# A change to a kernel

A Trainium2 kernel in raw Bass. Each change is traced through the code before it is run; then its result is given, and at the end why.

## The inputs

From the reference program:

~~~python
D_MODEL = 1024
BATCH = 1
SEQ = 256
DEPTH = 2
CHUNK = 64
N_A_LAYERS = DEPTH // 2
N_B_LAYERS = DEPTH - N_A_LAYERS
A_HEADS = 8
A_KEY_DIM = 128
A_VAL_DIM = D_MODEL // A_HEADS
A_FORGET_DIM = A_HEADS * A_KEY_DIM
A_IN_DIM = 2 * A_FORGET_DIM + 2 * D_MODEL
B_HEADS = 16
B_HEAD_DIM = D_MODEL // B_HEADS
B_DIM = B_HEADS * B_HEAD_DIM
B_PAST_CHUNKS = 8
B_BAND = (B_PAST_CHUNKS + 1) * CHUNK
REL_CLIP = 256
N_REL = REL_CLIP + CHUNK
FFN_DIM = -(-8 * D_MODEL // (3 * 256)) * 256
NORM_EPS = 1e-6
N_MOD = 6
MASK_VALUE = -1e30
MIN_FORGET = 1e-30
DEPTH_2 = 1
MEM_LEN = 256
EPS = 1e-6
HEAD_DIM = 64
ATTN_WIDTH = D_MODEL // 2
ATTN_Q_HEADS = ATTN_WIDTH // HEAD_DIM
ATTN_KV_HEADS = 2
ATTN_REP = ATTN_Q_HEADS // ATTN_KV_HEADS
KV_WIDTH = ATTN_KV_HEADS * HEAD_DIM
WINDOW = 128
ATTN_BLOCK = 128
SGU_WIDTH = D_MODEL - ATTN_WIDTH
SGU_GROUP_DIM = 64
SGU_GROUPS = SGU_WIDTH // SGU_GROUP_DIM
SGU_CHUNK = 128
IN_WIDTH = ATTN_WIDTH + 2 * KV_WIDTH + 2 * SGU_WIDTH
X_HEADS = 4
def setup_inputs(seed=0):
    out = dict(first_inputs(seed))
    for name, value in second_inputs(seed + 1).items():
        if name != "x":
            out[name + "_2"] = value
    return out
def setup_inputs(seed=0):
    import zlib
    import numpy as np
    out = dict(_drawn_inputs(seed))
    spreads = {}
    factors = {'norm_mix': 2.833,
     'a_out_norm': 3.177,
     'kv_norm': 8.0,
     'q_norm_2': 2.971,
     'attn_sinks_2': 3.686,
     'sgu_norm_2': 5.084,
     'norm_cross_2': 8.0,
     'norm_mem_2': 6.437,
     'cq_norm_2': 8.0,
     'ck_norm_2': 8.0,
     'norm_ffn_2': 8.0}
    for name, (base, spread) in spreads.items():
        noise = np.random.default_rng([zlib.crc32(name.encode()), seed]).standard_normal(out[name].shape)
        drawn = base * np.exp(spread * noise) if base else spread * noise
        out[name] = __import__('jax').numpy.asarray(drawn.astype(out[name].dtype))
    for name, factor in factors.items():
        out[name] = (out[name] * factor).astype(out[name].dtype)
    return out
~~~

## The kernel

This version passes the check below. Parts that the changes do not touch are left out, as marked.

~~~python
from contextlib import ExitStack
import concourse.bass as bass
from concourse import mybir
P = 128
ALU = mybir.AluOpType
ACT = mybir.ActivationFunctionType
F32 = mybir.dt.float32
F32R = mybir.dt.float32r
I32 = mybir.dt.int32
U8 = mybir.dt.uint8
AX = mybir.AxisListType.X
D = 1024
DC = D // P
T = 256
TB = T // P
FFN = 2816
FFI = FFN // 256
# ... lines 18 to 47 left out
def plan():
    slots, pieces, jobs = [], [], {}
# ... lines 50 to 54 left out
    def gemv(name, matrix, n):
        jobs[name] = [slot("gemv", matrix, 256 * i) for i in range(n)]
    def piece(s, half, job, engine=None):
        p = {"w": len(pieces), "slot": s["n"], "half": half, "engine": engine}
        if engine:
            if half == 0:
# ... lines 61 to 70 left out
    def linear(job, matrix, first, n, engine):
        for i in range(n):
            s = slot("lin", matrix, first + 256 * i)
            for half in range(2):
                piece(s, half, job, engine)
    done = [0]
    def ffn(layer, with_gemv):
        for i in range(FFI + 1):
            if i < FFI:
                for part, engine in (("gate", "act"), ("up", "dve")):
                    s = slot("lin", f"ffn_in{layer}", 256 * i + (FFN if part == "up" else 0))
                    for half in range(2):
                        piece(s, half, f"{part}{layer}_{i}", engine)
            if i > 0:
                s = slot("out", f"ffn_out{layer}", 256 * (i - 1))
                for half in range(2):
                    piece(s, half, f"down{layer}_{i - 1}")
            if with_gemv:
                jobs[f"gemv_ffn{i}"] = []
                for _ in range(3 if i < 8 else 2):
                    matrix, at = ("modkv", 256 * done[0]) if done[0] < 8 else ("mod1", 256 * (done[0] - 8))
                    jobs[f"gemv_ffn{i}"].append(slot("gemv", matrix, at))
                    done[0] += 1
    gemv("gemv_first", "mod0", 8)
    linear("zf", "a_in", D, 4, "act")
    linear("q", "a_in", 0, 4, "act")
    for r in range(8):
        part, first = ("v", 2 * D) if r < 4 else ("g", 3 * D)
        linear(part + str(r), "a_in", first + 256 * (r % 4), 1, "act")
        gemv(f"gemv_round{r}", "mod0", 2)
        for k, s in enumerate(jobs[f"gemv_round{r}"]):
# ... lines 102 to 105 left out
    linear("kv_v", "kv", D, 4, "act")
# ... lines 107 to 116 left out
def two_blocks(nc, x, c, mod_w, mod_b, norm_mix, norm_ffn, ffn_w_in, ffn_w_out, a_w_in, a_w_out, a_lb,
# ... lines 118 to 122 left out
    slots, pieces, jobs = plan()
# ... lines 124 to 128 left out
    for s in slots:
        if s["kind"] == "gemv":
            gemv_of[s["n"]] = len(gemv_of)
    NG = len(gemv_of)
    with ExitStack() as ctx:
        def sb(name, shape, dt=F32):
            return ctx.enter_context(nc.sbuf_tensor(name, shape, dt))
        def sem(name):
            return ctx.enter_context(nc.semaphore(name))
        ARENA = RING * SLOT + 19968
        arena = sb("arena", [P, ARENA])
        def part(at, *shape, base=RING * SLOT, rows=P):
            n = 1
            for k in shape:
                n *= k
            assert base + at + n <= ARENA
            flat = arena[0:rows, base + at:base + at + n]
            if len(shape) == 1:
                return flat
            names = "abcd"[:len(shape)]
            return flat.rearrange(f"p ({' '.join(names)}) -> p {' '.join(names)}",
                                  **{k: v for k, v in zip(names, shape)})
        ring = [arena[:, SLOT * n:SLOT * (n + 1)] for n in range(RING)]
        with ExitStack() as linear_only:
            wsplit = linear_only.enter_context(
                nc.sbuf_tensor("wsplit", [P, NBUF, 2, 1024], F32R))
            u = linear_only.enter_context(
                nc.sbuf_tensor("u", [P, 2, DC, T], F32R))
        late = sb("late", [P, RING * SLOT])
        hid = sb("hid", [P, 2, 2, 2, T], F32R)
        h = sb("h", [P, DC, T])
        sq = sb("sq", [P, DC, T])
        vec1 = sb("vec1", [P, 112])
        vec2 = sb("vec2", [P, ROWS2])
        ident = sb("ident", [P, P])
# ... lines 164 to 174 left out
        FP, GS, qA, kA, qd, kd = (part(2048 * i, HA, T) for i in range(6))
        vA = part(12288, TB, D)
        gA = part(14336, HA, T)
        attA = part(16384, HA, 3, P)
        silu_g = part(0, 2, 2, T)
        hidden = part(1024, 2, 2, T)
        qB, kB = part(0, DC, T), part(2048, DC, T)
        vB = part(4096, TB, D)
# ... lines 183 to 186 left out
        k_raw = part(1024, T)
        qW = part(1280, 4, T)
        kW = part(2304, T)
        vW = part(2560, TB, P)
        uW = part(2816, 4, T)
# ... lines 192 to 195 left out
        mix = part(7936, DC, T)
# ... lines 197 to 201 left out
        kX = part(15872, DC, T)
        vX = part(17920, TB, D)
        qX = part(4096, DC, T)
        mem_tok, memT = part(15872, TB, D), part(17920, DC, T)
        x_tok = part(0, TB, D)
        c_row = part(2304, P, rows=DC)
        rows1, rows2 = part(2048, P), part(2176, P)
        ps = ctx.enter_context(nc.psum_tensor("ps", [P, 8, 512], F32))
        lin = [ps[:, n, :].rearrange("p (c t) -> p c t", c=2) for n in range(2)]
        acc = ps[:, 2:6, :].rearrange("p b (c t) -> p (b c) t", t=T)
# ... lines 212 to 218 left out
        piece_done = sem("piece_done")
# ... lines 220 to 234 left out
        bc_done = sem("bc_done")
        scaled = sem("scaled")
        u_hi, u_lo = sem("u_hi"), sem("u_lo")
        x_ss = sem("x_ss")
        block = ctx.enter_context(nc.Block())
        def slot_use(n):
            return 16 * (n // RING + 1)
        def slot_src(s):
            w = matrices[s["matrix"]]
            if s["kind"] == "out":
                return w[s["at"]:s["at"] + 256, :].rearrange("(k p) n -> p k n", p=P)
            return w.rearrange("(k p) n -> p k n", p=P)[:, :, s["at"]:s["at"] + 256]
        def slot_dst(s):
            return ring[s["n"] % RING].rearrange("p (k n) -> p k n", k=2 if s["kind"] == "out" else DC)
        def piece_src(p):
            s = slots[p["slot"]]
            if s["kind"] == "out":
                return slot_dst(s)[:, :, 512 * p["half"]:512 * (p["half"] + 1)]
            return slot_dst(s)[:, :, P * p["half"]:P * (p["half"] + 1)]
        def piece_buf(p, lo):
            b = wsplit[:, p["w"] % NBUF, lo, :]
            return b.rearrange("p (k n) -> p k n", k=2 if slots[p["slot"]]["kind"] == "out" else DC)
        def wait_out(eng, p):
            eng.wait_ge(lin_out[p["engine"]], p["turn"])
        STATS = {name: i for i, name in enumerate(
            ("mix0", "ffn0", "kv", "mem", "ffn1", "mix_2", "cross", "moe"))}
        OPERANDS = {name: i for i, name in enumerate(
            ("mix0", "ffn0", "kv", "mix1", "mem", "ffn1", "mix_2", "mixed", "cross"))}
        SCALED_BEFORE = {"ffn0": 1, "kv": 2, "mem": 4, "ffn1": 5, "mix_2": 6, "cross": 8, "moe": 9}
        SQ_FREE = {"mix0": [], "ffn0": [], "kv": [(u_lo, 16)], "mem": [(u_lo, 32)],
                   "ffn1": [(u_lo, 40), (x_ss, 1)], "mix_2": [(u_lo, 48)], "cross": [(u_lo, 64)],
                   "moe": [(u_lo, 72)]}
        ld_c = sem("ld_c")
# ... lines 268 to 273 stand in the diff
        a_dec = sem("a_dec")
        a_fg = sem("a_fg")
        a_mm = sem("a_mm")
        a_cp = sem("a_cp")
        a_x = sem("a_x")
        a_o = sem("a_o")
        a_sq = sem("a_sq")
        a_ss = sem("a_ss")
        a_var, a_std, a_rs = sem("a_var"), sem("a_std"), sem("a_rs")
        a_diag = sem("a_diag")
        a_bc = sem("a_bc")
        a_t = sem("a_t")
        a_og = sem("a_og")
        a_g = sem("a_g")
        a_hi, a_lo = sem("a_hi"), sem("a_lo")
        out_done = sem("out_done")
        LAST = {job: ps_[-1]["w"] for job, ps_ in jobs.items() if "w" in ps_[-1]}
        masks = sb("masks", [P, 8, P], U8)
        xor_i = part(12288, 3, P)
        def pairs(job):
            return [jobs[job][n:n + 2] for n in range(0, len(jobs[job]), 2)]
        def bank(pair):
            return lin[pair[0]["out"] % 2]
        LEVELS = [1, 2, 4, 8, 16, 32, 64]
        def halves(m, H, upper):
            v = m.rearrange("p h (b two j) -> p (h b) two j", two=2, j=H)
            return v[:, :, 1 if upper else 0, :]
        HEADS = [("B", n) for n in range(HB)] + [("W", n) for n in range(HW)] + [("X", n) for n in range(HX)]
        FIRST = {"B": 0, "W": HB, "X": HB + HW}
        COUNT = {"B": HB, "W": HW, "X": HX}
        at_s = sem("at_s")
        at_b = sem("at_b")
        at_e = sem("at_e")
# ... lines 307 to 366 left out
        kdup = part(15360, 2, T)
        gst = part(12040, 8)
        k_std = part(12288, T)
        half_std = part(0, 2, T)
        MIXED = (4, 5, 6, 7, 0, 1, 2, 3)
        x_rstd = part(12288, 4, T)
# ... lines 373 to 401 left out
        hn_tok = part(12288, TB, D)
        xe = part(14336, DC, 2 * CAP)
        tt = part(15360, 512)
        y_sb = part(15872, D)
# ... lines 406 to 425 left out
        def _(sp):
            sp.dma_start(x_tok, x[0].rearrange("(b p) d -> p b d", p=P)).then_inc(ld_x, 16)
            for s in slots:
                n = s["n"]
                if n >= RING:
                    old = slots[n - RING]
                    if old["kind"] == "gemv":
# ... lines 433 to 446 left out
            for n in range(3):
# ... lines 448 to 451 left out
                else:
                    sp.wait_ge(piece_done, LAST["co"] + 1)
# ... lines 454 to 474 left out
        def _(pool):
            pool.memset(ones[:], 1.0).then_inc(const_done, 1)
            pool.memset(ident[:], 0.0).then_inc(const_done, 1)
            pool.memset(cact[:], 0.0).then_inc(const_done, 1)
            pool.wait_ge(const_done, 3)
            pool.affine_select(out=ident[:], in_=ident[:], compare_op=ALU.not_equal, fill=1.0, base=0,
# ... lines 481 to 494 left out
            for r, n in enumerate((P, P, NREL - 2 * P)):
# ... lines 496 to 539 left out
        def _(act):
            split = [0]
            def hi_upto(w):
                while split[0] <= min(w, len(pieces) - 1):
                    p = pieces[split[0]]
                    act.wait_ge(slot_in[p["slot"] % RING], slot_use(p["slot"]))
                    if p["w"] >= NBUF:
                        act.wait_ge(piece_done, p["w"] - NBUF + 1)
                    act.activation(piece_buf(p, 0), piece_src(p), ACT.Copy).then_inc(hi_done, 1)
                    split[0] += 1
            def result(pair):
                for p in pair:
                    hi_upto(p["w"] + LOOKAHEAD)
                act.wait_ge(piece_done, pair[1]["w"] + 1)
            def gemv_rows(s):
                g = gemv_of[s["n"]]
                act.wait_ge(gemv_mm, g + 1)
                act.activation(gsb[:, g % 2, :], gps(g), ACT.Copy).then_inc(gemv_sb, 1)
            def root(name):
                act.wait_ge(sum_done, STATS[name] + 1)
                act.activation(stat[:, 2:4], stps[:, 0:2], ACT.Sqrt, scale=1.0 / D, bias=EPS).then_inc(std_done, 1)
# ... lines 561 to 572 left out
            def operand_hi(name, shift, after, order=range(DC)):
                i = OPERANDS[name]
                if after is not None:
                    act.wait_ge(piece_done, after + 1)
                for n, c_ in enumerate(order):
# ... lines 578 to 581 left out
            for i, (row, n, src) in enumerate(((0, 48, mod_b[0]), (48, 16, kv_mod_b), (64, 48, mod_b[1]))):
# ... lines 583 to 618 left out
            for n, pair in enumerate(pairs("zf")):
                result(pair)
                act.activation(kd[:, 2 * n:2 * n + 2, :], bank(pair), ACT.Sigmoid).then_inc(lin_out["act"], 1)
            for n, pair in enumerate(pairs("q")):
                result(pair)
                act.activation(qA[:, 2 * n:2 * n + 2, :], bank(pair), ACT.Silu).then_inc(lin_out["act"], 1)
            for r in range(8):
# ... lines 626 to 629 left out
                if r < 4:
                    act.activation(vA[:, :, 256 * n:256 * (n + 1)], bank(pair), ACT.Copy).then_inc(lin_out["act"], 1)
# ... lines 632 to 634 left out
            for b in range(2):
                act.wait_ge(a_mm, 4 * 8 + b + 1)
                act.activation(attA[:, 4 * b:4 * b + 4, 1, :],
                               ps[:, 2 + b, :].rearrange("p (h t) -> p h t", h=4), ACT.Copy).then_inc(a_x, 1)
            act.wait_ge(u_lo, 8)
            for n in range(4):
                act.wait_ge(a_o, 2 * n + 2)
                act.activation(sq[:, 2 * n:2 * n + 2, :], acc[:, 2 * n:2 * n + 2, :], ACT.Square).then_inc(a_sq, 1)
            for n in range(2):
                act.activation(qA[:, 4 * n:4 * n + 4, :], acc[:, 4 * n:4 * n + 4, :], ACT.Copy,
                               scale=vec("a_out_norm")).then_inc(a_og, 1)
            act.wait_ge(a_var, 1)
            act.activation(stat[:, 16:32], stat[:, 0:16], ACT.Sqrt).then_inc(a_std, 1)
            for b in range(2):
                act.wait_ge(a_g, b + 1)
                act.activation(u[:, 0, 4 * b:4 * b + 4, :], sq[:, 4 * b:4 * b + 4, :], ACT.Copy).then_inc(a_hi, 1)
            hi_upto(jobs["a_out"][0]["w"] + LOOKAHEAD)
            def ffn_act(layer, name, shift, before):
                squares(name, h, added(before), before)
                root(name)
                operand_hi(name, shift, LAST[before])
                for i in range(FFI):
                    fi = layer * FFI + i
                    pair = jobs[f"gate{layer}_{i}"]
                    result(pair)
                    if i >= 2:
                        wait_out(act, jobs[f"up{layer}_{i - 2}"][1])
                    act.activation(silu_g[:, i % 2, :, :], bank(pair), ACT.Silu).then_inc(lin_out["act"], 1)
                    for p in jobs[f"up{layer}_{i}"]:
                        hi_upto(p["w"] + LOOKAHEAD)
                    if i > 0:
                        for p in jobs[f"down{layer}_{i - 1}"]:
                            hi_upto(p["w"] + LOOKAHEAD - 1)
                    wait_out(act, jobs[f"up{layer}_{i}"][1])
                    if fi >= 2:
                        act.wait_ge(piece_done, jobs[f"down{(fi - 2) // FFI}_{(fi - 2) % FFI}"][1]["w"] + 1)
                    act.activation(hid[:, fi % 2, 0, :, :], hidden[:, i % 2, :, :], ACT.Copy).then_inc(f_hi, 1)
# ... lines 672 to 678 stand in the diff
                        gemv_rows(s)
            ffn_act(0, "ffn0", lambda c_: mod[:, 24 + c_:25 + c_], "a_out")
            def attention_act(kind, hi_out, between=lambda i: None):
                first, n = FIRST[kind], COUNT[kind]
                r0, r1, every = runs(kind)
                def exps(i):
                    a = first + i
                    act.wait_ge(at_b, before_b(a + 1))
                    if i >= 2:
                        act.wait_ge(at_t, a - 1)
                    for m, r in enumerate((r0, r1)):
                        src = sc_sb[:, i % 2, r] if kind == "W" else ps[:, 2 + i % 2, r]
                        act.activation(pr_sb[:, i % 2, r], src, ACT.Exp,
                                       scale=q_rstd[:, 2 * i + m:2 * i + m + 1] if kind == "X" else 1.0,
                                       bias=small[:, 0, 2 * a + m:2 * a + m + 1],
                                       accum_out=small[:, 1, 2 * a + m:2 * a + m + 1]).then_inc(at_e, 1)
                def copy(i):
                    a = first + i
                    act.wait_ge(at_t, a + 1)
                    if i >= 2:
                        act.wait_ge(at_o, a - 1)
                    w = 128 * len(blocks(kind))
                    act.activation(pt_sb[:, i % 2, 0:w], ps[:, 4 + i % 2, 0:w], ACT.Copy).then_inc(at_pt, 1)
                def drain(i):
                    if drains(kind, i) is not None:
                        act.wait_ge(at_o, first + i + 1)
                        k, bank_ = o_bank(kind, i)
                        hi_out(i, bank_).then_inc(at_hi, 1)
                for i in range(n + 2):
                    if i < n:
                        exps(i)
                    if 1 <= i <= n:
                        copy(i - 1)
# ... lines 712 to 714 left out
            def kv_act():
# ... lines 716 to 718 left out
                for n, pair in enumerate(pairs("kv_k")):
                    result(pair)
                    act.activation(kB[:, 2 * n:2 * n + 2, :], bank(pair), ACT.Copy).then_inc(lin_out["act"], 1)
                for n, pair in enumerate(pairs("kv_v")):
                    result(pair)
                    act.activation(vB[:, :, 256 * n:256 * (n + 1)], bank(pair), ACT.Copy).then_inc(lin_out["act"], 1)
# ... lines 725 to 727 left out
            for n, pair in enumerate(pairs("b_q")):
                result(pair)
                act.activation(qB[:, 2 * n:2 * n + 2, :], bank(pair), ACT.Copy, scale=0.125).then_inc(lin_out["act"], 1)
# ... lines 731 to 734 left out
            def between_b(i):
# ... lines 736 to 739 left out
                while 2 * drained[0] + 2 <= done:
                    n, pair = drained[0], FILL[2 * drained[0]:2 * drained[0] + 2]
                    act.wait_ge(piece_done, pair[1]["w"] + 1)
                    if n < 4:
# ... lines 744 to 746 left out
                        act.activation(kX[:, 2 * n:2 * n + 2, :], bank(pair), ACT.Copy).then_inc(lin_out["act"], 1)
                    else:
                        m = n - 4
                        act.activation(vX[:, :, 256 * m:256 * (m + 1)], bank(pair), ACT.Copy)\
                            .then_inc(lin_out["act"], 1)
                    drained[0] += 1
            act.wait_ge(piece_done, LAST["b_q"] + 1)
            attention_act("B", lambda i, o: act.activation(qB[:, i // 2, :], o[:, 0:T], ACT.Copy), between_b)
            assert drained[0] == 8
            act.wait_ge(piece_done, LAST["cv"] + 1)
            act.wait_ge(at_hi, HB // 2)
            for c_ in range(DC):
                act.activation(u[:, 0, c_, :], qB[:, c_, :], ACT.Copy).then_inc(bo_hi, 1)
            act.wait_ge(x_ss, 1)
            act.activation(x_rstd, acc[:, 0:4, :], ACT.Sqrt, scale=1.0 / 256, bias=EPS).then_inc(x_std, 1)
# ... lines 762 to 770 left out
            act.activation(stat[:, 14:16], stat[:, 12:14], ACT.Sqrt, scale=1.0 / D, bias=EPS).then_inc(fin, 1)
            operand_hi("mix_2", None, LAST["up1_10"])
            def in2_act():
                for n, pair in enumerate(pairs("in2")):
# ... lines 775 to 777 left out
                    if n == 4:
                        act.wait_ge(w_ss, 1)
                        act.activation(stat[:, 16:32], stps[:, 0:16], ACT.Sqrt, bias=64 * EPS).then_inc(w_std, 1)
                        act.activation(k_std, acc[:, 0, :], ACT.Sqrt, scale=1.0 / 64, bias=EPS).then_inc(w_std, 1)
                    if n < 2:
                        act.activation(sq[:, 2 * n:2 * n + 2, :], bank(pair), ACT.Square).then_inc(w_sq, 1)
                        act.activation(qW[:, 2 * n:2 * n + 2, :], bank(pair), ACT.Copy,
                                       scale=vec("q_norm_2")).then_inc(lin_out["act"], 1)
                    elif n == 2:
                        act.activation(sq[:, 4, :], bank(pair)[:, 0, :], ACT.Square).then_inc(w_sq, 1)
                        act.activation(k_raw, bank(pair)[:, 0, :], ACT.Copy)
                        act.activation(vW, bank(pair)[:, 1, :].rearrange("p (b n) -> p b n", b=TB),
                                       ACT.Copy).then_inc(lin_out["act"], 1)
# ... lines 791 to 799 left out
            act.activation(kdup, acc[:, 0:2, :], ACT.Copy).then_inc(w_dc, 1)
            def between_w(i):
# ... lines 802 to 811 left out
                elif i == 6:
                    act.wait_ge(w_ss, 2)
                    act.activation(half_std[:, 1, :], lin[0][:, 0, :], ACT.Sqrt, scale=1.0 / 512, bias=EPS)\
# ... lines 815 to 818 left out
            attention_act("W", lambda i, o: act.activation(mix[:, i // 2, :], o[:, 0:T], ACT.Copy), between_w)
# ... lines 820 to 822 left out
            act.activation(half_std[:, 0, :], lin[1][:, 0, :], ACT.Sqrt, scale=1.0 / 512, bias=EPS).then_inc(w_std, 1)
# ... lines 824 to 829 left out
            for n, pair in enumerate(pairs("cq")):
# ... lines 831 to 834 left out
                for m in range(2):
                    ins = act.activation(qX[:, 2 * n + m, :], bank(pair)[:, m, :], ACT.Copy,
# ... lines 837 to 840 left out
            act.wait_ge(piece_done, LAST["cq"] + 1)
            act.wait_ge(x_rs, 5)
            act.wait_ge(x_n, 2)
            attention_act("X", lambda i, o: act.activation(
                u[:, 0, 2 * i:2 * i + 2, :], o.rearrange("p (c t) -> p c t", c=2), ACT.Copy))
# ... lines 846 to 852 left out
            act.activation(hn_tok, ps[:, 2:6, :].rearrange("p (b j) n -> p b (j n)", b=TB), ACT.Copy)\
# ... lines 854 to 856 left out
            def expert_act(n, k, with_gates):
# ... lines 858 to 861 left out
                act.activation(tt[:, 0:w], ps[:, 1, 0:w], ACT.Copy).then_inc(m_tc, 1)
                act.wait_ge(m_y, n + 1)
                for j in range(2):
                    act.activation(y_sb[64 * k:64 * k + 64, 512 * j:512 * (j + 1)], ps[64 * j:64 * j + 64, 6, :],
                                   ACT.Copy).then_inc(m_yc, 1)
# ... lines 867 to 877 left out
            act.activation(hn_tok[:, 0, 0:512], ps[:, 2, :], ACT.Copy).then_inc(m_out, 1)
            act.wait_ge(m_out, 2)
            act.activation(hn_tok[:, 1, 0:512], ps[:, 4, :], ACT.Copy).then_inc(m_out, 1)
        @block.vector
        def _(dve):
            split = [0]
            def lo_upto(w):
                while split[0] <= min(w, len(pieces) - 1):
                    p = pieces[split[0]]
                    dve.wait_ge(hi_done, p["w"] + 1)
                    dve.tensor_tensor(piece_buf(p, 1), piece_src(p), piece_buf(p, 0).bitcast(F32),
                                      ALU.subtract).then_inc(lo_done, 1)
                    split[0] += 1
            def result(pair):
                for p in pair:
                    lo_upto(p["w"] + LOOKAHEAD)
                dve.wait_ge(piece_done, pair[1]["w"] + 1)
# ... lines 895 to 905 left out
            def norm_rstd(name):
# ... lines 907 to 915 left out
                for b in range(TB):
                    dve.tensor_scalar(diag[:, b, :], ident[:], stat[:, 4 + b:5 + b], None, ALU.mult)\
# ... lines 918 to 936 left out
            def add_gated(job, gate):
                for n, pair in enumerate(pairs(job)):
                    result(pair)
                    for m in range(2):
                        c_ = 2 * n + m
                        ins = dve.scalar_tensor_tensor(out=h[:, c_, :], in0=bank(pair)[:, m, :],
                                                       scalar=gate(c_) if gate else 1.0, in1=h[:, c_, :],
# ... lines 944 to 949 left out
            for b in range(2):
                dve.wait_ge(setup_t, 3 + b)
                dve.tensor_copy(h[:, 4 * b:4 * b + 4, :], acc[:, 4 * b:4 * b + 4, :]).then_inc(setup_c, 1)
# ... lines 953 to 974 left out
            for n, H in enumerate(LEVELS):
# ... lines 976 to 990 left out
            for n, p in enumerate(jobs["zf"]):
# ... lines 992 to 1013 left out
            def products(n):
                H = LEVELS[n]
                last = lambda upper: halves(FP, H, upper)[:, :, H - 1:H].to_broadcast([P, HA * T // (2 * H), H])
# ... lines 1017 to 1045 left out
            for n in range(16):
# ... lines 1047 to 1050 left out
                dve.tensor_scalar(diag[:, n % 4, :], ident[:], stat[:, 32 + n:33 + n], None, ALU.mult)\
                   .then_inc(a_diag, 1)
                if n % 8 == 7:
# ... lines 1054 to 1060 left out
                    dve.tensor_tensor(sq[:, four, :], qA[:, four, :],
                                      ps[:, 0:2, :].rearrange("p b (c t) -> p (b c) t", t=T), ALU.mult)\
                       .then_inc(a_g, 1)
            for b in range(2):
                dve.wait_ge(a_hi, b + 1)
                dve.tensor_tensor(u[:, 1, 4 * b:4 * b + 4, :], sq[:, 4 * b:4 * b + 4, :],
                                  u[:, 0, 4 * b:4 * b + 4, :].bitcast(F32), ALU.subtract).then_inc(a_lo, 1)
            dve.wait_ge(gemv_col, 2)
            dve.tensor_tensor(mod[:, 16:48], modps[:, 16:48], vec1[:, 16:48], ALU.add).then_inc(mod_done, 1)
            dve.wait_ge(mod_done, 3)
            dve.scalar_tensor_tensor(out=gain[:, 1, :], in0=mod[:, 32:40], scalar=1.0,
                                     in1=vec2[:, VEC["norm_ffn"]:VEC["norm_ffn"] + DC],
                                     op0=ALU.add, op1=ALU.mult).then_inc(mod_done, 1)
            add_gated("a_out", lambda c_: mod[:, 16 + c_:17 + c_])
            def ffn_dve(layer, name, gains, shift, gate, between=lambda i: None):
                norm_rstd(name)
                lo_upto(jobs[f"gate{layer}_0"][0]["w"] + LOOKAHEAD - 1)
                operand(name, h, gains, shift)
                for i in range(FFI):
                    fi = layer * FFI + i
                    for p in jobs[f"gate{layer}_{i}"]:
                        lo_upto(p["w"] + LOOKAHEAD)
                    pair = jobs[f"up{layer}_{i}"]
                    result(pair)
                    wait_out(dve, jobs[f"gate{layer}_{i}"][0])
                    if fi >= 2:
                        dve.wait_ge(f_lo, fi - 1)
                    dve.tensor_tensor(hidden[:, i % 2, :, :], silu_g[:, i % 2, :, :], bank(pair),
                                      ALU.mult).then_inc(lin_out["dve"], 1)
                    if i > 0:
                        for p in jobs[f"down{layer}_{i - 1}"]:
                            lo_upto(p["w"] + LOOKAHEAD - 1)
                    between(i)
                    dve.wait_ge(f_hi, fi + 1)
# ... lines 1095 to 1103 stand in the diff
                    lambda c_: mod[:, 40 + c_:41 + c_])
            def attention_dve(kind, lo_out, between=lambda i: None):
                first, n = FIRST[kind], COUNT[kind]
                r0, r1, every = runs(kind)
                def scores(i):
                    a, at = first + i, before_b(first + i)
                    if i >= 2:
                        dve.wait_ge(at_e, 2 * (a - 1))
                    src, maxima = ps[:, 2 + i % 2, :], small[:, 0, 2 * a:2 * a + 2]
                    if kind == "W":
                        dve.tensor_copy(sc_sb[:, i % 2, 0:386:385],
                                        sinks[:, i:i + 1].to_broadcast([P, 2])).then_inc(at_b, 1)
                    dve.wait_ge(at_s, a + 1)
                    if kind == "W":
                        for m, (c0, c1) in enumerate(((0, P), (P, 3 * P))):
                            dve.scalar_tensor_tensor(out=sc_sb[:, i % 2, 1 + c0:1 + c1], in0=src[:, c0:c1],
                                                     scalar=q_rstd[:, 2 * i + m:2 * i + m + 1],
                                                     in1=winmask[:, c0 // P:c1 // P, :].rearrange("p b k -> p (b k)"),
                                                     op0=ALU.mult, op1=ALU.add).then_inc(at_b, 1)
                        dve.wait_ge(at_b, at + 3)
                        src = sc_sb[:, i % 2, :]
                    for m, r in enumerate((r0, r1)):
                        dve.tensor_reduce(out=maxima[:, m:m + 1], in_=src[:, r], axis=AX, op=ALU.max,
                                          negate=True).then_inc(at_b, 1)
                    if kind == "X":
                        dve.wait_ge(at_b, at + 2)
                        dve.tensor_tensor(maxima, maxima, q_rstd[:, 2 * i:2 * i + 2], ALU.mult).then_inc(at_b, 1)
                def probs(i):
                    a = first + i
                    dve.wait_ge(at_e, 2 * a + 2)
                    dve.reciprocal(small[:, 2, 2 * a:2 * a + 2], small[:, 1, 2 * a:2 * a + 2]).then_inc(at_p, 1)
                    dve.wait_ge(at_p, 3 * a + 1)
                    for m, r in enumerate((r0, r1)):
# ... lines 1137 to 1174 left out
            for b in range(2):
                dve.wait_ge(x_tp, b + 1)
                dve.tensor_copy(memT[:, 4 * b:4 * b + 4, :], acc[:, 4 * b:4 * b + 4, :]).then_inc(x_tc, 1)
# ... lines 1178 to 1204 left out
            for b in range(TB):
                dve.tensor_scalar(diag[:, 2 + b, :], ident[:], stat[:, 8 + b:9 + b], None, ALU.mult).then_inc(fin, 1)
            dve.wait_ge(fin, 8)
            for c_ in range(DC):
                dve.scalar_tensor_tensor(out=h[:, c_, :], in0=h[:, c_, :], scalar=vec("final_norm", c_),
                                         in1=ps[:, 4, 0:T], op0=ALU.mult, op1=ALU.mult).then_inc(res_done, 1)
# ... lines 1211 to 1228 left out
            def between_w(i):
# ... lines 1230 to 1237 left out
                elif i == 2:
                    for b in range(2):
                        dve.wait_ge(w_s, b + 1)
                        dve.tensor_tensor(mix[:, 4 + 2 * b:6 + 2 * b, :], lin[b], uW[:, 2 * b:2 * b + 2, :],
# ... lines 1242 to 1340 left out
            def tokens(pair, half):
                dve.wait_ge(m_g, 2 * pair + half + 1)
                dve.tensor_copy(xe[:, 4 * half:4 * half + 4, :].rearrange("p k s -> p (k s)"), ps[:, 7, :])\
# ... lines 1344 to 1378 left out
            with dve.If(more > 0):
                with dve.Fori(0, NE) as e:
                    for p_ in range(3):
# ... lines 1382 to 1384 left out
                        for half in range(2):
                            tokens(3 * e + NE // 2 + p_, half)
# ... lines 1387 to 1394 left out
        def _(pe):
            col = [0]
            def linear(p, by_token=False, arriving=None, order=range(DC)):
                pe.wait_ge(lo_done, p["w"] + 1)
                if p["half"] == 0 and p["engine_before"]:
                    pe.wait_ge(lin_out[p["engine_before"]], p["turn_before"])
                o, hi, lo = lin[p["out"] % 2][:, p["half"], :], piece_buf(p, 0), piece_buf(p, 1)
                blocks = range(TB) if by_token else range(1)
                for b in blocks:
                    for at, k in enumerate(order):
                        if arriving:
                            pe.wait_ge(arriving[0], arriving[1] + at + 1)
                        for n, (w_, x_) in enumerate(((hi, 0), (hi, 1), (lo, 0))):
                            first, last = at == 0 and n == 0, at == DC - 1 and n == 2
                            if by_token:
                                mm = pe.matmul(o[:, P * b:P * (b + 1)], u[:, x_, k, P * b:P * (b + 1)],
                                               w_[:, k, :], start=first, stop=last)
                            else:
                                mm = pe.matmul(o, w_[:, k, :], u[:, x_, k, :], start=first, stop=last)
                mm.then_inc(piece_done, 1)
            def linear_tokens(pair):
# ... lines 1416 to 1420 left out
                for b in range(TB):
                    for k in range(DC):
                        for n, (w_, x_) in enumerate(((0, 0), (0, 1), (1, 0))):
                            mm = pe.matmul(lin[p["out"] % 2][:, b, :].rearrange("p (c n) -> p c n", c=2),
                                           u[:, x_, k, P * b:P * (b + 1)],
                                           wsplit[:, first_buf:first_buf + 2, w_, P * k:P * (k + 1)],
                                           start=(k == 0 and n == 0), stop=(k == DC - 1 and n == 2))
                mm.then_inc(piece_done, 2)
# ... lines 1429 to 1436 left out
            def gemv(some):
                for s in some:
                    g = gemv_of[s["n"]]
                    if g in (8, 24):
                        pe.wait_ge(mod_done, {8: 1, 24: 3}[g])
                    if g >= 2:
                        pe.wait_ge(gemv_sb, g - 1)
                    pe.wait_ge(slot_in[s["n"] % RING], slot_use(s["n"]))
                    w_ = slot_dst(s)
                    for k in range(DC):
                        j = k % 4
                        mm = pe.matmul(gps(g)[32 * j:32 * j + 32, :], cact[:, k, :], w_[:, k, :],
                                       start=(k < 4), stop=(k >= 4))
                    if col[0] < g:
                        column(g - 1, gemv_mm)
                    else:
                        mm.then_inc(gemv_mm, 1)
# ... lines 1454 to 1468 left out
            def project(job, name, arriving):
                for n, pair in enumerate(pairs(job)):
# ... lines 1471 to 1485 left out
            pe.transpose(ps[:, 1, 384:384 + DC], c_row, ident[0:DC, 0:DC]).then_inc(c_t, 1)
            pe.wait_ge(act_order, 1)
            gemv(jobs["gemv_first"][:4])
            pe.wait_ge(ld_vec, 16 * 21)
            pe.transpose(ps[:, 0, 0:112], rows1[0:112, :], ident[0:112, 0:112]).then_inc(setup_t, 1)
            pe.transpose(ps[:, 1, 0:ROWS2], rows2[0:ROWS2, :], ident[0:ROWS2, 0:ROWS2]).then_inc(setup_t, 1)
            pe.wait_ge(ld_x, 16)
            for c_ in range(DC):
                for b in range(TB):
                    mm = pe.transpose(acc[:, c_, P * b:P * (b + 1)], x_tok[:, b, P * c_:P * (c_ + 1)], ident[:])
                if c_ % 4 == 3:
                    mm.then_inc(setup_t, 1)
            gemv(jobs["gemv_first"][4:])
# ... lines 1499 to 1502 left out
            for n, p in enumerate(jobs["zf"] + jobs["q"]):
# ... lines 1504 to 1520 left out
            for r in range(8):
                pair = jobs[("v" if r < 4 else "g") + str(r)]
                gemv(jobs[f"gemv_round{r}"][0:1])
# ... lines 1524 to 1527 left out
                gemv(jobs[f"gemv_round{r}"][1:2])
# ... lines 1529 to 1533 left out
            for b in range(2):
                pe.wait_ge(a_cp, 28 + b + 1)
                for n in range(4):
                    mm = pe.matmul(ps[:, 2 + b, P * n:P * (n + 1)], kd[:, 4 * b + n, 0:P], qd[:, 4 * b + n, P:T],
                                   start=True, stop=True)
                mm.then_inc(a_mm, 1)
            pe.wait_ge(a_x, 2)
            pe.wait_ge(a_cp, 32)
            for hh in range(HA):
                pe.matmul(acc[:, hh, :], vA[:, 0, P * hh:P * (hh + 1)], attA[:, hh, 0:2, :], start=True, stop=False)
                pe.matmul(acc[:, hh, P:T], vA[:, 1, P * hh:P * (hh + 1)], attA[:, hh, 2, :], start=False,
                          stop=True).then_inc(a_o, 1)
            for hh in range(HA):
                pe.wait_ge(a_sq, hh // 2 + 1)
                for b in range(TB):
                    mm = pe.matmul(stps[:, 2 * hh + b:2 * hh + b + 1], sq[:, hh, P * b:P * (b + 1)], ones[:, 0:1],
                                   start=True, stop=True)
            mm.then_inc(a_ss, 1)
            wait_out(pe, jobs["g7"][-1])
            for hh in range(HA):
                if hh >= 4:
                    pe.wait_ge(a_g, 1)
                for b in range(TB):
                    pe.wait_ge(a_diag, 2 * hh + b + 1)
                    pe.matmul(lin[hh % 4 // 2][:, hh % 2, P * b:P * (b + 1)], ones[:], diag[:, (2 * hh + b) % 4, :],
                              start=True, stop=True).then_inc(a_bc, 1)
            pe.wait_ge(a_g, 2)
            pe.wait_ge(a_lo, 2)
            project("a_out", "ffn0", None)
            def ffn_pe(layer, name):
                spread(name)
                for i in range(FFI + 1):
                    if i < FFI:
                        for n, p in enumerate(jobs[f"gate{layer}_{i}"] + jobs[f"up{layer}_{i}"]):
                            linear(p, arriving=(u_lo, 8 * OPERANDS[name]) if i == 0 and n == 0 else None)
                    if i > 0:
                        fi = layer * FFI + i - 1
# ... lines 1571 to 1588 stand in the diff
                first, n = FIRST[kind], COUNT[kind]
                def scores(i):
                    a = first + i
                    if i >= 2 and kind == "W":
                        pe.wait_ge(at_b, before_b(a - 1))
                    elif i >= 2:
                        pe.wait_ge(at_e, 2 * (a - 1))
                    o = ps[:, 2 + i % 2, :]
                    if bias:
                        pe.matmul(o[:, 0:3 * P], flip, bias(i), start=True, stop=False)
                    for block_ in range(TB):
                        at, w = ((0, 256), (256, 256))[block_] if kind == "X" else ((0, 128), (128, 256))[block_]
                        for k in range(chunks):
                            mm = pe.matmul(o[:, at:at + w], queries(i, k)[:, P * block_:P * (block_ + 1)],
                                           keys(i, k)[:, 0:w], start=(k == 0 and not bias),
                                           stop=(k == chunks - 1 and not (bias and block_ == 0)))
                    mm.then_inc(at_s, 1)
                def turn_(i):
                    a = first + i
                    pe.wait_ge(at_p, 3 * a + 3)
                    if i >= 2:
                        pe.wait_ge(at_pt, a - 1)
                    for at, place in blocks(kind):
                        mm = pe.transpose(ps[:, 4 + i % 2, P * place:P * (place + 1)],
                                          pr_sb[:, i % 2, at:at + P], ident[:])
                    mm.then_inc(at_t, 1)
                def outputs(i):
                    a = first + i
                    k, bank_ = o_bank(kind, i)
                    pe.wait_ge(at_pt, a + 1)
                    if k - {"B": 0, "W": 8, "X": 12}[kind] >= 2:
                        pe.wait_ge(at_hi, k - 1)
# ... lines 1621 to 1623 left out
                    if kind == "X":
                        for m in range(2):
                            for b in range(TB):
                                mm = pe.matmul(bank_[:, T * m:T * (m + 1)], values(i, b, m), pt[:, T * b:T * (b + 1)],
                                               start=(b == 0), stop=(b == 1))
                    else:
                        rows = slice(64 * (i % 2), 64 * (i % 2) + 64)
                        pe.matmul(bank_[rows, 0:T], values(i, 0, 0), pt[:, 0:T], start=True, stop=False)
                        mm = pe.matmul(bank_[rows, P:T], values(i, 1, 0), pt[:, T:T + P], start=False, stop=True)
# ... lines 1633 to 1647 left out
            for r, n in enumerate((P, P, NREL - 2 * P)):
                mm = pe.transpose(ps[0:HB, 2, P * r:P * r + n], rel_rows[0:n, r, :], ident[0:n, 0:n])
            mm.then_inc(b_relt, 1)
            spread("kv")
            for n, p in enumerate(jobs["kv_k"]):
# ... lines 1653 to 1657 left out
            for c_ in range(DC):
                for b in range(TB):
                    mm = pe.transpose(acc[:, c_, P * b:P * (b + 1)], mem_tok[:, b, P * c_:P * (c_ + 1)], ident[:])
                if c_ % 4 == 3:
                    mm.then_inc(x_tp, 1)
            for n, p in enumerate(jobs["b_q"]):
# ... lines 1664 to 1677 left out
            half = lambda t_, i: t_[64 * (i % 2):64 * (i % 2) + 64, i // 2, :]
            attention_pe("B", lambda i, k: half(kB, i), lambda i, k: half(qB, i),
# ... lines 1680 to 1683 left out
            for hh in range(HX):
                for k in range(2):
                    mm = pe.matmul(acc[:, hh, :], ones[:], sq[:, 2 * hh + k, :], start=(k == 0), stop=(k == 1))
# ... lines 1687 to 1695 left out
            for g in range(8):
                mm = pe.transpose(ps[:, 2 + g // 4, P * (g % 4):P * (g % 4 + 1)], wRow[:, g, :], ident[:])
                if g % 4 == 3:
                    mm.then_inc(w_tp, 1)
            for n, p in enumerate(jobs["in2"][:8]):
                linear(p, by_token=(n == 5), arriving=(u_lo, 48) if n == 0 else None)
# ... lines 1702 to 1713 left out
            pe.matmul(acc[:, 0, :], pair_ones, sq[:, 4, :], start=True, stop=True).then_inc(w_ss, 1)
# ... lines 1715 to 1719 left out
            for kv in range(2):
                for hf in range(2):
                    mm = pe.matmul(acc[64 * hf:64 * hf + 64, kv, :], ident[:, 64 * kv:64 * kv + 64], kW,
# ... lines 1723 to 1725 left out
            def between_w(i):
                if i == 1:
                    pe.wait_ge(w_n, 4)
                    wait_out(pe, jobs["in2"][-1])
                    for g in range(8):
                        for b in range(TB):
                            o = lin[g // 4][64 * (g % 2):64 * (g % 2) + 64, g % 4 // 2, P * b:P * (b + 1)]
# ... lines 1733 to 1738 left out
            def half_sum(half, squared):
                pe.wait_ge(w_sq, squared)
                for k in range(4):
                    mm = pe.matmul(lin[1 - half][:, 0, :], ones[:], sq[:, 4 * half + k, :], start=(k == 0),
# ... lines 1743 to 1745 left out
            attention_pe("W", lambda i, k: kdup[64 * (i % 2):64 * (i % 2) + 64, i // 4, :],
                         lambda i, k: half(qW, i), lambda i, b, m: vW[:, b, 64 * (i // 4):64 * (i // 4) + 64], 1,
                         between=between_w)
            half_sum(0, 8)
            for n, p in enumerate(jobs["out2"]):
# ... lines 1751 to 1753 left out
            for n, p in enumerate(jobs["cq"]):
# ... lines 1755 to 1765 left out
            attention_pe("X", lambda i, k: kX[:, 2 * i + k, :], lambda i, k: qX[:, 2 * i + k, :],
                         lambda i, b, m: vX[:, b, T * i + P * m:T * i + P * (m + 1)], 2)
# ... lines 1768 to 1777 left out
            for b in range(TB):
                for c_ in range(DC):
                    mm = pe.transpose(ps[:, 2 + 2 * b + c_ // 4, P * (c_ % 4):P * (c_ % 4 + 1)],
                                      sq[:, c_, P * b:P * (b + 1)], ident[:])
                mm.then_inc(m_tok, 1)
            pe.wait_ge(m_tokc, 1)
            for b in range(TB):
                for c_ in range(DC):
                    pe.matmul(ps[:, 2 + 2 * b + c_ // 4, P * (c_ % 4):P * (c_ % 4 + 1)],
                              h[:, c_, P * b:P * (b + 1)], ident[:], start=(c_ % 4 == 0), stop=False,
# ... lines 1788 to 1794 left out
            def gather(pair, half, selected):
                pe.wait_ge(m_s, selected)
                if not isinstance(pair, int) or pair > 0 or half > 0:
                    pe.wait_ge(m_x, 2 * pair + half)
                for c_ in range(4):
                    for b in range(TB):
                        mm = pe.matmul(ps[:, 7, P * c_:P * (c_ + 1)],
                                       hn_tok[:, b, P * (4 * half + c_):P * (4 * half + c_ + 1)], sel[:, b, :],
# ... lines 1803 to 1815 left out
            def turn_e(n, with_gates):
# ... lines 1817 to 1819 left out
                for m in range(2):
                    mm = pe.transpose(ps[:, 1, P * m:P * (m + 1)], hid_e[:, P * m:P * (m + 1)], ident[:])
                for b in range(TB if with_gates else 0):
                    mm = pe.transpose(ps[:, 1, 256 + P * b:256 + P * (b + 1)], gate_sel[:, b, :], ident[:])
                mm.then_inc(m_t, 1)
            def down(n, w_, loaded):
# ... lines 1826 to 1842 left out
            def middle(n, k, w_, copied, loaded, pair=None):
# ... lines 1844 to 1851 left out
                down(n, w_, loaded // 2)
# ... lines 1853 to 1858 left out
            down(0, 0, 16)
# ... lines 1860 to 1868 left out
            with pe.If(more > 0):
                with pe.Fori(0, NE) as e:
                    for p_ in range(3):
                        n = 3 * e + NE + p_
                        for half in range(2):
                            gather(3 * e + NE // 2 + p_, half, 2 * n + 2)
                        up(6 * e + NE + 2 * p_ + 2, 0, 0, 32 * e + 16 * NE + 32)
                        turn_e(n, True)
                        down(n, 0, 16 * e + 8 * NE + 16)
# ... lines 1878 to 1884 left out
def kernel(**inputs):
# ... lines 1886 to 1895 left out
    out = nc.dram_tensor("out_0", (1, T, D), F32, kind="ExternalOutput")
# ... lines 1897 to 1899 left out
~~~

## The check

Each version is built for the chip and then run in the instruction-level simulator with its race detector on. The run must end, and the outputs must be finite and agree with the reference within bounds. A version can fail by a data race, a semaphore race, a deadlock, NaN or inf, wrong values, a read of memory that it has not written, or a refusal by the build. The simulator fills memory that was never written with NaN and refuses most reads of bytes that still belong to an earlier tile. The race detector takes semaphore waits and drains, with what follows from them, as order. Queue order serves between TensorE's matmuls and transposes, except in the row-tile case below; on another engine it does not order a compute instruction's write after an earlier compute instruction's read, whatever the distance. It also counts as data races, when nothing orders them, two engines on one PSUM bank and 32-partition quadrant, reads included; two matmuls from different row tiles of one tiling mode into one bank and quadrant; and two Pool instructions in which different Q7 cores both read or both write the same 16 partitions, the cores being counted from each operand's start partition. A wait on an engine's compute instruction covers its earlier compute instructions. Most reads of SBUF or PSUM bytes last written under another tensor's name are refused, padding included.

## Change 1, to the kernel above

~~~diff
--- before.py
+++ after.py
@@ -268,6 +268,12 @@
         c_t = sem("c_t")
         f_hi, f_lo = sem("f_hi"), sem("f_lo")
         acc_done = sem("acc_done")
+        staged_act, staged_dve = sem("staged_act"), sem("staged_dve")
+        turned_back = sem("turned_back")
+        by_token = lambda b, j: ps[:, 2 + 2 * b + j, :]
+        staged = part(4096, TB, D)
+        def turned(c_):
+            return lin[c_ // 2][:, c_ % 2, :] if c_ < 4 else by_token((c_ - 4) // 2, 0)[:, T * (c_ % 2):T * (c_ % 2) + T]
         res_done = sem("res_done")
         a_prep = sem("a_prep")
         a_init = sem("a_init")
@@ -672,7 +678,10 @@
                     if layer == 0:
                         for s in jobs[f"gemv_ffn{i}"]:
                             gemv_rows(s)
-                for p in jobs[f"down{layer}_{FFI - 1}"]:
+                for j, p in enumerate(jobs[f"down{layer}_{FFI - 1}"]):
+                    act.wait_ge(piece_done, p["w"] + 1)
+                    act.activation(staged[:, 0, 512 * j:512 * (j + 1)], by_token(0, j), ACT.Copy)\
+                        .then_inc(staged_act, 1)
                     hi_upto(p["w"] + LOOKAHEAD)
                 if layer == 0:
                     for s in jobs[f"gemv_ffn{FFI}"]:
@@ -1095,9 +1104,12 @@
                     dve.tensor_tensor(hid[:, fi % 2, 1, :, :], hidden[:, i % 2, :, :],
                                       hid[:, fi % 2, 0, :, :].bitcast(F32), ALU.subtract).then_inc(f_lo, 1)
                 lo_upto(LAST[f"down{layer}_{FFI - 1}"] + LOOKAHEAD - 1)
+                for j, p in enumerate(jobs[f"down{layer}_{FFI - 1}"]):
+                    dve.wait_ge(piece_done, p["w"] + 1)
+                    dve.tensor_copy(staged[:, 1, 512 * j:512 * (j + 1)], by_token(1, j)).then_inc(staged_dve, 1)
                 for c_ in range(DC):
-                    dve.wait_ge(piece_done, jobs[f"down{layer}_{FFI - 1}"][c_ // 4]["w"] + 1)
-                    dve.scalar_tensor_tensor(out=h[:, c_, :], in0=acc[:, c_, :], scalar=gate(c_), in1=h[:, c_, :],
+                    dve.wait_ge(turned_back, DC * layer + 2 * (c_ // 2) + 2)
+                    dve.scalar_tensor_tensor(out=h[:, c_, :], in0=turned(c_), scalar=gate(c_), in1=h[:, c_, :],
                                              op0=ALU.mult, op1=ALU.add).then_inc(acc_done, 1)
             dve.wait_ge(mod_done, 4)
             ffn_dve(0, "ffn0", lambda c_: gain[:, 1, c_:c_ + 1], lambda c_: mod[:, 24 + c_:25 + c_],
@@ -1571,18 +1583,28 @@
                         pe.wait_ge(f_lo, fi + 1)
                         for p in jobs[f"down{layer}_{i - 1}"]:
                             pe.wait_ge(lo_done, p["w"] + 1)
-                            for jj in range(4):
-                                c_ = 4 * p["half"] + jj
+                            for b in range(TB):
                                 for k in range(2):
                                     for n, (lo, x_) in enumerate(((0, 0), (0, 1), (1, 0))):
-                                        mm = pe.matmul(acc[:, c_, :], piece_buf(p, lo)[:, k, P * jj:P * (jj + 1)],
-                                                       hid[:, fi % 2, x_, k, :],
-                                                       start=(i == 1 and c_ % 2 == 0 and k == 0 and n == 0),
+                                        mm = pe.matmul(by_token(b, p["half"]), hid[:, fi % 2, x_, k, P * b:P * (b + 1)],
+                                                       piece_buf(p, lo)[:, k, :],
+                                                       start=(i == 1 and k == 0 and n == 0),
                                                        stop=(i == FFI and k == 1 and n == 2),
                                                        skip_group_check=True)
                             mm.then_inc(piece_done, 1)
-                    if layer == 0:
+                    if layer == 0 and i < FFI:
                         gemv(jobs[f"gemv_ffn{i}"])
+                if layer == 0:
+                    gemv(jobs[f"gemv_ffn{FFI}"][:1])
+                for c_ in range(DC):
+                    if c_ % 4 == 0:
+                        pe.wait_ge(staged_act, 2 * layer + c_ // 4 + 1)
+                        pe.wait_ge(staged_dve, 2 * layer + c_ // 4 + 1)
+                    for b in range(TB):
+                        mm = pe.transpose(turned(c_)[:, P * b:P * (b + 1)], staged[:, b, P * c_:P * (c_ + 1)], ident[:])
+                    mm.then_inc(turned_back, 1)
+                if layer == 0:
+                    gemv(jobs[f"gemv_ffn{FFI}"][1:])
             ffn_pe(0, "ffn0")
             column(NG - 1)
             def attention_pe(kind, keys, queries, values, chunks, bias=None, between=lambda i: None):
~~~

### Trace

1. The hunks in order.
   - Declarations: semaphores `staged_act`, `staged_dve`, `turned_back`. `by_token(b, j)` is bank 2+2b+j. `staged` is arena floats 4096..6143 past the ring. `turned(c_)` is banks 0, 0, 1, 1, 2, 2, 4, 4 for c_ = 0..7.
   - ScalarE: in the last down job, each piece now waits `piece_done`, copies bank 2+j to `staged[:, 0, ...]`, then calls `hi_upto`.
   - VectorE: copies bank 4+j to `staged[:, 1, ...]`. The `h` update reads `turned(c_)` after a `turned_back` wait.
   - TensorE: the down product is token-major. Eight pairs of transposes follow it, and `gemv_ffn11` is split around them.

2. Shapes of the new matmul. The stationary operand is `hid[:, fi % 2, x_, k, P*b:P*(b+1)]`, [128, 128]. The moving operand is `piece_buf(p, lo)[:, k, :]`, where 1024 floats are viewed as k=2, n=512, so it is [128, 512]. The output is 512 fp32, exactly one bank, which meets the one-bank rule on the Trainium skill's PSUM page. The pairs (0,0), (0,1), (1,0) are still hi·hi, w_hi·x_lo and w_lo·x_hi. The contraction runs over 256 hidden rows as two k, as before.

3. Are the start flags right? `start=(i == 1 and k == 0 and n == 0)` is true once for each (b, half), and each such pair owns a bank: 2 and 4 for half 0, 3 and 5 for half 1. No start clears another group's bits. Trips i=2..11 accumulate. `mm.then_inc(piece_done, 1)` follows the b loop, so it covers both token blocks.

4. Does staging collide with the second half? After half 0, ScalarE reads bank 2 and VectorE reads bank 4, while TensorE writes banks 3 and 5. After half 1 they read banks 3 and 5. TensorE then writes banks 0 and 1 once both staged counts reach 2·layer+1. Before c_=4 it waits for 2·layer+2, so all four staging copies are over when banks 2 and 4 are rewritten. These accesses are disjoint or ordered.

5. Are banks 0 and 1 free for `turned(0..3)`? Their last readers are the Silu of gate_10 and the multiply of up_10. TensorE passed `pe.wait_ge(f_lo, fi + 1)` at i=11. That increment follows `dve.wait_ge(f_hi, fi + 1)`, which follows `wait_out(act, up_10)` on ScalarE and its earlier Silu. Both readers are covered.

6. The VectorE wait `DC * layer + 2 * (c_ // 2) + 2`: layer 0 gives 2, 2, 4, 4, 6, 6, 8, 8 and layer 1 gives 10 to 16. Each bank holds two c_, so a bank is read only when both its transposes are complete. For c_=0 TensorE may be in bank 1 while VectorE reads bank 0. For c_=4 it may be in bank 4 while bank 2 is read. No shared bank.

7. Orientation. `staged[:, b, P*c_:P*(c_+1)]` is tokens by features, and its transpose lands at `turned(c_)[:, P*b:P*(b+1)]`, features by tokens. c_=0..3 needs columns 0..511, written by j=0, and c_=4..7 needs the j=1 copies. Both halves of every slice have a writer and a wait. The operands are fp32 in SBUF with an fp32 PSUM output, which is legal.

8. Can ScalarE's new wait block the split of the last weights? Call the last up piece w0. Then down_9 is w0+1, w0+2 and down_10 is w0+3, w0+4. Before the wait ScalarE has split up to w0+1+LOOKAHEAD, so w0+3 is ready if LOOKAHEAD is at least 2. TensorE waits `lo_done` piece by piece, so half 0 can finish before half 1 is split. After copy j=0, `hi_upto(w0+3+LOOKAHEAD)` supplies w0+4. The constant is in left-out lines. The `LOOKAHEAD - 1` idiom suits a value above 1.

9. Does VectorE hang in `lo_upto(LAST + LOOKAHEAD - 1)`, which is w0+3+LOOKAHEAD? It needs `hi_done` of that same piece, which ScalarE issues right after copy j=0 and before waiting for w0+4. That split needs `piece_done` of w0+4+LOOKAHEAD−NBUF. If NBUF is above LOOKAHEAD, at most w0+3 is asked for. Then no cycle.

10. The split gemv. `gemv_ffn11[0]` with index g needs `gemv_sb` for g−2, and `column(g-1, gemv_mm)` presumably needs rows g−1. Both come from ScalarE's i=10 `gemv_rows`, which precedes the staging waits. `gemv_ffn11[1]` now follows the transposes and keeps its ring slot longer. Would the look-ahead between the two ScalarE copies need that slot? The slots are down10, gemv, gemv, then kv at +3. Piece w0+3+LOOKAHEAD lies at slot +3 plus (LOOKAHEAD−2)//2. Reaching +2+RING would take LOOKAHEAD of at least 2·RING. NBUF buffers of 8 KiB bound LOOKAHEAD, and the arena already holds much of SBUF, so this is far off. Its column wait needs the row of `gemv_ffn11[0]`, issued by ScalarE after both copies without waiting on later TensorE work except through `hi_upto(w0+4+LOOKAHEAD)`, bounded the same way.

11. Who else holds floats 4096..6143? `qA` is finished, since `a_g` precedes the a_out product. `vB` is written after layer 0's staging: the kv results follow the transposes on TensorE, which had waited for `staged_dve`. In layer 1 `vB` was last read in attention B, before ffn1. `qX` comes later. `silu_g` and `hidden` end at 2048. Lines 192 to 195 are left out and fill some of 3840..7935 for the window phase; whether a DMA prefetches there during ffn1 is not visible.

12. Who next writes banks 0..4? kv linear products wait `u_lo`, after all `h` updates. The relative-position transposes write `ps[0:HB, 2, ...]` soon after `ffn_pe(0)`. Bank 2 is now read for c_=4, 5, where it was read for c_=0, 1. The wait ahead of them is in lines 1633 to 1647, left out. A wait for all eight `acc_done` covers it and a wait for two would not; no printed line decides.

13. The `acc_done` increments stay at eight per layer, in c_ order, so `squares` still sees the right counts. Each new semaphore has one incrementing engine, so no wait can be met by the wrong one.

14. Weighing. No fault follows from the printed lines. The riskiest new access is the reuse of bank 2 for `turned(4)` and `turned(5)`. Inside the FFN it is closed by `pe.wait_ge(staged_act, 2 * layer + c_ // 4 + 1)`. The residual risk is a data race through an unseen wait or occupant. The forecast is a pass.

Verdict before the run: it passes the check (chance of passing: 66 in 100).

### Result

The version passed the check. It also gave the right result on a Trainium2 chip.

## Why change 1 passed

A near version failed with a data race:

~~~text
PsumBankConflict: PSUM bank conflict (core 0): DVE READ(ps) and the earlier PE WRITE(ps) both use PSUM bank 0, partitions 0-31, and nothing orders them: the earlier instruction is PE instruction #3071 and engine DVE is only synchronized with PE instructions through #3069.
Prior Instruction I-7903 :  PE Matmult out=[dt.float32@ps_set+384:[[4096, 128], [1, 128]]] in=[dt.float32@ident_set:[[128, 128], [1, 128]], dt.float32@arena_set+17536:[[32256, 128], [1, 128]]] start_tensor_calc=True stop_tensor_calc=True is_transpose=True tile_size=(128, 128) tile_position=(0, 0)  update:S[turned_back]++1
[cut]
~~~

From that version to this one:

~~~diff
--- before.py
+++ after.py
@@ -1109,5 +1109,5 @@
                     dve.tensor_copy(staged[:, 1, 512 * j:512 * (j + 1)], by_token(1, j)).then_inc(staged_dve, 1)
                 for c_ in range(DC):
-                    dve.wait_ge(turned_back, DC * layer + c_ + 1)
+                    dve.wait_ge(turned_back, DC * layer + 2 * (c_ // 2) + 2)
                     dve.scalar_tensor_tensor(out=h[:, c_, :], in0=turned(c_), scalar=gate(c_), in1=h[:, c_, :],
                                              op0=ALU.mult, op1=ALU.add).then_inc(acc_done, 1)
~~~

`turned(c_)` packs two feature chunks into each PSUM bank: 0 and 1 share bank 0, 2 and 3 bank 1, 4 and 5 bank 2, 6 and 7 bank 4. TensorE runs on through these chunks while VectorE updates `h`. This version waits for `DC * layer + 2 * (c_ // 2) + 2`, which is 2, 2, 4, 4, 6, 6, 8, 8 in layer 0 and 10 to 16 in layer 1. Both chunks of a bank are therefore written before VectorE reads it.

The near version waited for `DC * layer + c_ + 1`, so at `c_ = 0` one increment was enough. Its message names PE instruction #3071, which increments `turned_back` and writes `ps_set+384`. That is `turned(1)` with b = 1, since 256 + 128 = 384. VectorE was ordered only through #3069, so the read is that of `turned(0)`, whose wait one increment meets: other columns, same bank 0. The check's rule, backed by the PSUM skill page, counts two engines on one bank and 32-partition quadrant, at any address.

Reuse of banks 2 and 4 is closed by the `staged_act` and `staged_dve` waits at `c_ % 4 == 0`. Banks 0 and 1 are free through `pe.wait_ge(f_lo, fi + 1)` at i = 11.

The trace in hindsight. The forecast was right. Step 6 decided it: it computed 2, 2, 4, 4, 6, 6, 8, 8 and said that a bank is read only when both chunks are complete. Step 14 named the reuse of bank 2 as the riskiest access instead; that wait also holds, but the near run broke in bank 0. Steps 8 and 10 rested on the unprinted `LOOKAHEAD`, `column` and the slot order after the FFN; the run ended, so no deadlock lay there. Step 11 rested on unseen buffers and step 12 on the unseen wait before the relative-position transposes. The simulator pass settles both for the checker, without showing which line does it. The right result on the chip is a separate run.

To carry over. When transposes or matmuls pack several results into one PSUM bank and another engine drains them one by one, check that each wait covers every TensorE write into that bank and 32-partition quadrant that is not otherwise ordered with the read, not just the columns read.
